# A change to a kernel

A Trainium2 kernel in raw Bass. Each change is traced through the code before it is run; then its result is given, and at the end why.

## The inputs

From the reference program:

~~~python
D_MODEL = 2048
BATCH = 1
SEQ = 256
DEPTH = 1
N_META = 16
SSM_WIDTH = D_MODEL // 2
SSM_GROUP = 16
SSM_GROUPS = SSM_WIDTH // SSM_GROUP
SSM_STATE = 64
DT_MIN = 1e-3
DT_MAX = 1e-1
HEAD_DIM = 128
N_HEADS = (D_MODEL // 2) // HEAD_DIM
N_KV_HEADS = 2
ATTN_WIDTH = N_HEADS * HEAD_DIM
KV_WIDTH = N_KV_HEADS * HEAD_DIM
WINDOW = 128
BLOCK = 128
N_BRANCH = 2
IN_COLS = SSM_WIDTH + ATTN_WIDTH + 2 * KV_WIDTH + N_BRANCH * D_MODEL
PEER_HEADS = 8
PEER_KEYS = 128
PEER_N_EXPERTS = PEER_KEYS * PEER_KEYS
PEER_QDIM = 256
PEER_TOPK = 16
PEER_TOKEN_BLOCK = 256
NORM_EPS = 1e-6
NEG_INF = -1e30
kernel_name = "hybrid_s5_swa_peer_encoder"
_drawn_inputs = setup_inputs
def setup_inputs(seed: int = 0) -> dict:
    key = jax.random.key(seed)
    ks = jax.random.split(key, 28)
    f32 = jnp.float32
    def nrm(k, shape, scale):
        return jax.random.normal(k, shape, f32) * scale
    G, P, C = SSM_GROUPS, SSM_STATE, SSM_GROUP
    n = jnp.arange(P, dtype=f32)
    return {
        "x": nrm(ks[0], (BATCH, SEQ, D_MODEL), 1.0),
        "meta_tokens": nrm(ks[1], (N_META, D_MODEL), 1.0),
        "norm_mix": 1.0 + nrm(ks[2], (DEPTH, D_MODEL), 0.05),
        "w_in": nrm(ks[3], (DEPTH, D_MODEL, IN_COLS), D_MODEL ** -0.5),
        "b_gate": nrm(ks[4], (DEPTH, N_BRANCH * D_MODEL), 0.02),
        "ssm_lam_re": -0.5 + nrm(ks[5], (DEPTH, 2, G, P), 0.01),
        "ssm_lam_im": math.pi * n + nrm(ks[6], (DEPTH, 2, G, P), 0.01),
        "ssm_log_dt": jax.random.uniform(ks[7], (DEPTH, 2, G), f32, math.log(DT_MIN), math.log(DT_MAX)),
        "ssm_b_re": nrm(ks[8], (DEPTH, 2, G, P, C), (2.0 * C) ** -0.5),
        "ssm_b_im": nrm(ks[9], (DEPTH, 2, G, P, C), (2.0 * C) ** -0.5),
        "ssm_c_re": nrm(ks[10], (DEPTH, 2, G, C, P), 0.5),
        "ssm_c_im": nrm(ks[11], (DEPTH, 2, G, C, P), 0.5),
        "ssm_d": nrm(ks[12], (DEPTH, SSM_WIDTH), 1.0),
        "ssm_w_glu": nrm(ks[13], (DEPTH, SSM_WIDTH, SSM_WIDTH), SSM_WIDTH ** -0.5),
        "ssm_b_glu": nrm(ks[14], (DEPTH, SSM_WIDTH), 0.02),
        "attn_sink": nrm(ks[15], (DEPTH, N_HEADS), 1.0),
        "w_proj_ssm": nrm(ks[16], (DEPTH, SSM_WIDTH, D_MODEL), SSM_WIDTH ** -0.5),
        "w_proj_attn": nrm(ks[17], (DEPTH, ATTN_WIDTH, D_MODEL), ATTN_WIDTH ** -0.5),
        "w_out": nrm(ks[18], (DEPTH, D_MODEL, D_MODEL), D_MODEL ** -0.5),
        "norm_ffn": 1.0 + nrm(ks[19], (DEPTH, D_MODEL), 0.05),
        "peer_w_q": nrm(ks[20], (DEPTH, D_MODEL, PEER_HEADS * PEER_QDIM), D_MODEL ** -0.5),
        "peer_k1": nrm(ks[21], (DEPTH, PEER_HEADS, PEER_KEYS, PEER_QDIM // 2), (PEER_QDIM // 2) ** -0.5),
        "peer_k2": nrm(ks[22], (DEPTH, PEER_HEADS, PEER_KEYS, PEER_QDIM // 2), (PEER_QDIM // 2) ** -0.5),
        "peer_u": nrm(ks[23], (DEPTH, PEER_N_EXPERTS, D_MODEL), D_MODEL ** -0.5),
        "peer_v": nrm(ks[24], (DEPTH, PEER_N_EXPERTS, D_MODEL), 0.5),
        "norm_final": 1.0 + nrm(ks[25], (D_MODEL,), 0.05),
    }
def setup_inputs(seed=0):
    import zlib
    import numpy as np
    out = dict(_drawn_inputs(seed))
    spreads = {}
    factors = {'b_gate': 5.237, 'ssm_lam_re': 6.799, 'ssm_b_glu': 5.101, 'attn_sink': 5.299}
    for name, (base, spread) in spreads.items():
        noise = np.random.default_rng([zlib.crc32(name.encode()), seed]).standard_normal(out[name].shape)
        drawn = base * np.exp(spread * noise) if base else spread * noise
        out[name] = __import__('jax').numpy.asarray(drawn.astype(out[name].dtype))
    for name, factor in factors.items():
        out[name] = (out[name] * factor).astype(out[name].dtype)
    return out
~~~

## The kernel

This version passes the check below. Parts that the changes do not touch are left out, as marked.

~~~python
from contextlib import ExitStack
import concourse.bass as bass
from concourse import mybir
import numpy as np
F32 = mybir.dt.float32
F32R = mybir.dt.float32r
U32 = mybir.dt.uint32
ALU = mybir.AluOpType
ACT = mybir.ActivationFunctionType
AX_X = mybir.AxisListType.X
P = 128
D = 2048
KT = D // P
META, SEQ = 16, 256
L = META + SEQ
TT = SEQ // P
SSM_W, GROUPS, GC, ST = 1024, 64, 16, 64
CT = SSM_W // P
NST = 2 * GROUPS * ST // P
SPC = NST // CT
HEADS, KVH, HD = 8, 2, 128
WINDOW = 128
GATES = 2 * D // P
PH, NK, TOPK = 8, 128, 16
EPS = 1e-6
RING = 4
# ... lines 27 to 31 left out
W_UK, W_V, W_Q, W_GATE, W_GLU, W_PROJ, W_OUT, W_PQ, W_END = 0, 10, 12, 20, 52, 56, 72, 88, 104
COLS, _at = {}, 0
for _name, _n in (("gmix", KT), ("bgate", GATES), ("dskip", CT), ("bglu", CT), ("sink", HEADS),
                  ("lam_re", NST), ("lam_im", NST), ("log_dt", NST), ("iota", L), ("ident", P),
                  ("alibi", TT * L), ("iota16", TOPK), ("gffn", KT)):
# ... lines 37 to 43 stand in the diff
        def sem(name):
            return top.enter_context(nc.semaphore(name))
        def sbt(stack, name, shape, dt=F32):
            return stack.enter_context(nc.sbuf_tensor(name, shape, dt))
        def over(*tensors):
            with ExitStack() as its:
                got = [sbt(its, name, shape, F32R) for name, shape in tensors]
            return got
        prm = sbt(top, "prm", [P, NPAR])
        low_ring, = over(("low_ring", [P, RING, D]))
# ... lines 54 to 62 left out
        magic = sbt(top, "magic", [P, 1])
        mix = ExitStack()
# ... lines 65 to 69 left out
        vr = sbt(mix, "vr", [P, TT, KVH * HD])
        ybL, = over(("ybL", [P, HEADS, SEQ]))
        ybT = sbt(mix, "ybT", [P, HEADS, SEQ])
        yT = sbt(mix, "yT", [P, CT, SEQ])
        wh3, = over(("wh3", [P, 2, D]))
        gates = sbt(mix, "gates", [P, GATES * SEQ])
        qT = sbt(mix, "qT", [P, 2, SEQ])
        uP, = over(("uP", [P, 2, 2, L]))
        pr = sbt(mix, "pr", [P, 2, L + 1])
# ... lines 79 to 85 stand in the diff
        cwt = sbt(mix, "cwt", [P, 2, SPC, 2, 32])
        pre = ExitStack()
# ... lines 88 to 104 stand in the diff
        post.close()
# ... lines 106 to 113 stand in the diff
        squares = [a[:, :, :].rearrange("p k t -> p (k t)") for a in (ybT, yT)]
        gt = gates[:, :].rearrange("p (b k t) -> p b k t", b=2, k=KT)
        exp_ = ExitStack()
        uv = sbt(exp_, "uv", [P, UV, 2, D])
# ... lines 118 to 120 left out
        gb = sbt(exp_, "gb", [P, 2, D])
# ... lines 122 to 124 left out
        kr = sbt(exp_, "kr", [P, 2 * NK])
# ... lines 126 to 137 left out
        ps = top.enter_context(nc.psum_tensor("ps", [P, 8, 512], F32))
# ... lines 139 to 141 left out
        ident = col("ident")
        iota = col("iota")
# ... lines 144 to 161 left out
        s_wdone = sem("s_wdone")
# ... lines 163 to 176 left out
        s_al = sem("s_al")
        s_bw = [sem("s_bw0"), sem("s_bw1")]
        s_cw = [sem("s_cw0"), sem("s_cw1")]
# ... lines 180 to 185 stand in the diff
        s_ab = sem("s_ab")
        s_gin = sem("s_gin")
        s_gst = sem("s_gst")
        s_oc, s_os = sem("s_oc"), sem("s_os")
        s_re = sem("s_re")
        s_y = sem("s_y")
        s_ye = sem("s_ye")
# ... lines 193 to 220 left out
        PPL = SPC
        PPC = SPC // 2
# ... lines 223 to 225 left out
        BODIES = CT // 2
        def behind(b, t, k):
            return (b, t - k) if t >= k else (b - 1, t - k + PPL)
        def place(t):
            return t // PPC, t % 2, t % PPC // 2
# ... lines 231 to 236 stand in the diff
            return halves[:, 4 + q, :]
        def gate_half(b, t, half):
            return 4 * b + (2 * t + half) // 4, (2 * t + half) % 4
        def flat(ap):
            return ap.rearrange("p a n -> p (a n)")
        @block.sync
        def _(sp):
            def load_weights(n0, i):
                for s in range(RING):
                    sp.wait_ge(s_wdone, n0 + s + 1 + RING * i)
# ... lines 247 to 249 left out
            sp.dma_start(xs[0:META, TT, :], meta).then_inc(s_x[TT], 16)
            for t in range(TT):
                sp.dma_start(xn[:, t, :], x[t * P:(t + 1) * P, :]).then_inc(s_x[t], 16)
            sp.dma_start(prm[:, :], par).then_inc(s_par, 16)
            with sp.Fori(0, W_GATE // RING) as i:
                load_weights(0, i)
            with sp.Fori(0, CT // 2) as b:
                for cc in range(2):
# ... lines 258 to 264 stand in the diff
            load_weights(W_GLU, 0)
            for t in range(TT):
                sp.dma_start(xn[:, t, :], x[t * P:(t + 1) * P, :]).then_inc(s_x[t], 16)
            with sp.Fori(1, (W_PQ - W_GLU) // RING + 1) as i:
                load_weights(W_GLU, i)
            sp.wait_ge(s_hs, 4 + TT * 4)
            sp.dma_start(keyt[:, :, :, :].rearrange("p h s n -> p (h s n)"), keys).then_inc(s_key, 16)
            sp.dma_start(gb[:, 0, :], gffn).then_inc(s_gbd, 16)
            sp.dma_start(gb[:, 1, :], gfin).then_inc(s_gfd, 16)
            with sp.Fori(0, (W_END - W_PQ) // RING - 1) as i:
                load_weights(W_PQ + RING, i)
            for t in range(TT):
                for c in range(2):
                    sp.wait_ge(s_fin, 2 * t + c + 1)
                    cols = slice(c * D // 2, (c + 1) * D // 2)
                    sp.dma_start(out[t * P:(t + 1) * P, cols], xn[:, t, cols]).then_inc(s_out, 16)
            sp.wait_ge(s_out, 2 * 16 * TT)
        @block.gpsimd
        def _(pool):
            pool.sem_inc(s_msum, 2)
            pool.wait_ge(s_high, 1)
            pool.tensor_tensor(low_ring[:, 0, :], ring[:, 0, :], high_slot(0), ALU.subtract).then_inc(s_first, 1)
# ... lines 287 to 319 left out
            for T in range(TT):
                with pool.Fori(0, PH // 2) as g:
                    for hh in range(2):
                        hd = T * PH + 2 * g + hh
                        pool.wait_ge(s_eid, hd + 1)
                        for j in range(TOPK):
                            m = hd * TOPK + j
                            s = j % UV
                            at = bass.IndirectOffsetOnAxis(ap=eid[:, hh, j:j + 1], axis=0)
# ... lines 329 to 335 left out
        def _(act):
# ... lines 337 to 404 left out
            def turns(b, t):
                n = PPL * b + t
                cc = t // PPC
                if t % PPC == 0:
                    act.wait_ge(s_scur, 2 * (2 * b + cc) + 2)
                act.wait_ge(s_ang, n + 1)
                at = units(t).start
# ... lines 412 to 433 stand in the diff
                act.wait_ge(s_oc, n + 1)
                act.wait_ge(s_os, n + 1)
                nc.scalar.activation(trig[:, s, 0, :, :], ang[:, s, :, :], ACT.Abs).then_inc(s_abs, 1)
                nc.scalar.activation(trig[:, s, 1, :, :], ang[:, s, :, :], ACT.Sin, scale=-TWO_PI).then_inc(s_trg, 1)
                act.wait_ge(s_abs, n + 1)
                nc.scalar.activation(trig[:, s, 0, :, :], trig[:, s, 0, :, :], ACT.Sin, scale=-TWO_PI,
                                     bias=halfpi[:, :]).then_inc(s_trg, 1)
            def gate(b, t):
                g = SPC * b + t
                act.wait_ge(s_wdone, RING + W_GATE + 1 + g)
# ... lines 444 to 455 stand in the diff
                        cos_sin(*behind(b, t, 1))
                    if t % PPC == 0:
# ... lines 458 to 476 stand in the diff
            nc.scalar.activation(ybH[:, :, :], ybT[:, :, :], ACT.Copy).then_inc(s_ybh, 1)
            act.wait_ge(s_gs, 2 + GATES)
            part = GATES * SEQ // CT
            for m in range(CT):
                if m % 2 == 0:
                    act.wait_ge(s_glu, m // 2 + 1)
                else:
                    act.wait_ge(s_wdone, RING + W_GLU + m // 2 + 1)
# ... lines 485 to 492 left out
            with act.Fori(0, KT // 4) as i:
                for q in range(4):
                    act.wait_ge(s_wdone, RING + W_PROJ + q + 1 + 4 * i)
                    high(W_PROJ + q + 2, i)
                    act.wait_ge(s_msum, 3 + q + 4 * i)
                    nc.scalar.activation(flat(mH[:, bass.ds(q + 4 * i, 1), :]), fresh[:, q, :], ACT.Copy).then_inc(s_mh, 1)
# ... lines 499 to 560 left out
            for T in range(TT):
# ... lines 562 to 572 left out
                                         accum_out=st[:, 4 + n:5 + n]).then_inc(s_fsq, 1)
                act.wait_ge(s_frt, 3 * T + 3)
# ... lines 575 to 581 stand in the diff
            dve.sem_inc(s_ang, 2)
            dve.sem_inc(s_ye, 2)
            dve.sem_inc(s_pm, 2)
            dve.sem_inc(s_hL, 4)
            dve.sem_inc(s_hs, 4)
            dve.sem_inc(s_dot, UV)
            n_v = [0]
            def step(ins):
                n_v[0] += 1
                ins.then_inc(s_v, 1)
                dve.wait_ge(s_v, n_v[0])
# ... lines 593 to 595 left out
            def low(n, i=0):
                dve.wait_ge(s_high, nth_high(n) + 1 + RING * i)
                nc.vector.tensor_tensor(low_ring[:, n % RING, :], ring[:, n % RING, :],
                                        high_slot(n), ALU.subtract).then_inc(s_low, 1)
            def discretise():
# ... lines 601 to 633 left out
                yield step(nc.vector.tensor_tensor(d[14], d[14], d[15], ALU.add))
# ... lines 635 to 637 left out
                yield step(nc.vector.tensor_tensor(d[16], d[16], d[17], ALU.add))
                yield step(nc.vector.tensor_tensor(d[16], d[16], d[14], ALU.mult))
                yield step(nc.vector.tensor_tensor(d[18], d[13], lre, ALU.mult))
                yield step(nc.vector.tensor_tensor(d[19], d[12], lim, ALU.mult))
# ... lines 642 to 648 stand in the diff
                yield step(ins)
            def rstd(dst, ss, v, root):
# ... lines 651 to 653 left out
                step(nc.vector.tensor_scalar(ss, ss, -0.5, 1.5, ALU.mult, ALU.add))
                step(nc.vector.tensor_tensor(dst, dst, ss, ALU.mult))
            def factors(a, b, g):
                dve.wait_ge(s_sq, 2 + g)
                nc.vector.tensor_scalar(st[:, 3 + a:3 + b], st[:, a:b], 1.0 / D, EPS, ALU.mult, ALU.add).then_inc(s_ms, 1)
# ... lines 659 to 663 left out
            dve.sem_inc(s_meta, 1)
# ... lines 665 to 688 left out
            def softmax_back(h, qb):
# ... lines 690 to 693 left out
                nc.vector.tensor_scalar(pr[:, qb, 0:L], pr[:, qb, 0:L], sm[:, qb, 2:3], None, ALU.mult).then_inc(s_pn, 1)
            def weights_T(h, qb):
                a = 2 * h + qb
                dve.wait_ge(s_pt, a + 1)
                nc.vector.tensor_copy(pT[0:META, qb, 0:P], ps[0:META, 2 + qb, 0:P]).then_inc(s_pT, 1)
# ... lines 699 to 712 left out
            dve.wait_ge(s_uk, 2 + W_V)
            def scalars(b, cc):
# ... lines 715 to 735 stand in the diff
                dve.wait_ge(s_tb, n + 1)
                nc.vector.scalar_tensor_tensor(ang[:, s, :, :], ang[:, s, :, :], MAGIC, tb[:, s, :, :],
                                               ALU.subtract, ALU.subtract).then_inc(s_ang, 1)
            def input_products(b, t):
                s, n = t % 2, PPL * b + t
# ... lines 741 to 749 stand in the diff
                n = PPL * b + t
                dve.wait_ge(s_ab, 2 * n + 4)
                nc.vector.tensor_tensor(pa[:, :, 0, :], pa[:, :, 0, :], pb[:, :, 0, :], ALU.add).then_inc(s_gin, 1)
                nc.vector.tensor_tensor(pa[:, :, 1, :], pa[:, :, 1, :], pb[:, :, 1, :], ALU.subtract).then_inc(s_gin, 1)
            def scans(b, t):
                n, cc = PPL * b + t, t // PPC
                at = units(t).start
# ... lines 757 to 785 stand in the diff
                if t >= 3 or not first:
                    real_parts(*behind(b, t, 3))
# ... lines 788 to 821 stand in the diff
            for m in range(CT):
                dve.wait_ge(s_sig, m + 1)
                nc.vector.tensor_tensor(fresh[:, m % 4, :], yT[:, m, :], qT[:, m % 2, :], ALU.mult).then_inc(s_gv, 1)
# ... lines 825 to 827 left out
                nc.vector.tensor_tensor(yaL[:, m, :], fresh[:, m % 4, :], yaH[:, m, :], ALU.subtract).then_inc(s_ya, 1)
# ... lines 829 to 831 left out
            with dve.Fori(0, KT // 4) as i:
                for q in range(4):
                    dve.wait_ge(s_wdone, RING + W_PROJ + 1 + q + 4 * i)
# ... lines 835 to 868 left out
            def select(hd, hh):
# ... lines 870 to 881 left out
                def rows(ap):
# ... lines 883 to 886 left out
                cf, of = cand[:, :, :].rearrange("p a b -> p (a b)"), oh[:, :, :].rearrange("p a b -> p (a b)")
# ... lines 888 to 931 left out
            for T in range(TT):
# ... lines 933 to 937 left out
                nc.vector.tensor_reduce(st[:, 10:11], st[:, 4:8], AX_X, ALU.add).then_inc(s_frt, 1)
                dve.wait_ge(s_frt, 3 * T + 2)
                nc.vector.tensor_scalar(st[:, 11:12], st[:, 10:11], 1.0 / D, EPS, ALU.mult, ALU.add).then_inc(s_frt, 1)
# ... lines 941 to 944 left out
                for c in range(2):
                    cols = slice(c * D // 2, (c + 1) * D // 2)
# ... lines 947 to 949 left out
        def _(pe):
            pe.sem_inc(s_wdone, RING)
            pe.sem_inc(s_bu, PPL)
# ... lines 953 to 958 stand in the diff
                w = wtile(n0, KT, P)
                for k in range(kts):
                    ins = nc.tensor.matmul(dst, w[:, block0 + k, :], rhs(k), start=(k == 0), stop=(k == kts - 1))
                return ins
            def split_product(dst, n0, xh, xl, ks=range(KT), block0=0, last=KT - 1):
# ... lines 964 to 1043 left out
            def half_gate(b, t, half):
# ... lines 1045 to 1054 left out
                ins.then_inc(*((s_wdone, 1) if half else (s_gh, 1)))
# ... lines 1056 to 1070 left out
            values(HEADS - 1, 1)
            pe.wait_ge(s_yb, 2 * HEADS)
            pe.wait_ge(s_pT, 4 * HEADS)
# ... lines 1074 to 1123 stand in the diff
                if t == 0:
                    state_inputs(*behind(BODIES, 0, 1))
                state_outputs(*behind(BODIES, t, 3))
                if t < LAG:
                    half_gate(*behind(BODIES, t, LAG), 1)
            pe.wait_ge(s_gel, 1)
            pe.wait_ge(s_ab, 2 + NST)
            for m in range(CT):
# ... lines 1132 to 1135 left out
                product(ps[:, 2 + m % 2, 0:SEQ], W_GLU + m // 2, lambda k: yT[:, k, :], kts=CT, block0=CT * (m % 2)
                        ).then_inc(*((s_glu, 1) if m % 2 == 0 else (s_wdone, 1)))
# ... lines 1138 to 1155 left out
            for c in range(4):
                pe.wait_ge(s_hs, 2 * c + 2)
                for g in range(4):
# ... lines 1159 to 1163 left out
                    for k in range(4 * g, 4 * g + 4):
                        for T in range(TT):
                            dst, rows = ps[:, 2 * ((c + 1) % 2) + T, :], slice(T * P, (T + 1) * P)
# ... lines 1167 to 1246 left out
def lay_out(a):
# ... lines 1248 to 1252 left out
    def rows(w, c):
# ... lines 1254 to 1270 left out
    bias = np.where(dist <= WINDOW, -dist, np.float32(-1e30)).astype(np.float32)
# ... lines 1272 to 1277 left out
        np.broadcast_to(np.arange(L, dtype=np.float32), (P, L)), np.eye(P, dtype=np.float32), alibi,
        np.broadcast_to(np.arange(TOPK, dtype=np.float32), (P, TOPK)), column(f("norm_ffn")[0], KT)], axis=1)
# ... lines 1280 to 1304 left out
~~~

## The check

Each version is built for the chip and then run in the instruction-level simulator with its race detector on. The run must end, and the outputs must be finite and agree with the reference within bounds. A version can fail by a data race, a semaphore race, a deadlock, NaN or inf, wrong values, a read of memory that it has not written, or a refusal by the build. The simulator fills memory that was never written with NaN and refuses most reads of bytes that still belong to an earlier tile.

## Change 1, to the kernel above

~~~diff
--- before.py
+++ after.py
@@ -37,7 +37,10 @@
     COLS[_name] = (_at, _at + _n)
     _at += _n
 NPAR = _at
-NSC = 6
+NSC = 11
+NSCUR = 9
+H2 = L // 2
+KEPT = SEQ // 2 + 1
 def build(nc, W, keys, par, bw, cw, meta, x, gffn, gfin, u_tab, v_tab, out):
     top = ExitStack()
     with top:
@@ -79,7 +82,9 @@
         pT = sbt(mix, "pT", [P, 2, 3 * P])
         sm = sbt(mix, "sm", [P, 2, 4])
         scal = sbt(mix, "scal", [P, CT, NSC, SPC])
-        scur = sbt(mix, "scur", [P, 2, NSC, SPC])
+        scur = sbt(mix, "scur", [P, 2, NSCUR, SPC])
+        acur = sbt(mix, "acur", [P, 2, SPC])
+        eye32 = sbt(mix, "eye32", [P, 32])
         ucur = sbt(mix, "ucur", [P, 2, L])
         bwL, = over(("bwL", [P, 2, 2, 2, P]))
         bwt = sbt(mix, "bwt", [P, 2, 2, 2, P])
@@ -88,17 +93,19 @@
         hL = sbt(pre, "hL", [P, KT, L], F32R)
         pre.close()
         scan = ExitStack()
-        bwH = sbt(scan, "bwH", [P, 2, 2, 2, P], F32R)
-        cp = sbt(scan, "cp", [P, 2, 2, SPC, 32])
+        bwH = sbt(scan, "bwH", [P, 2, 2, 2, 2, P], F32R)
+        abL = sbt(scan, "abL", [P, 2, 2, 2, P], F32R)
+        cp = sbt(scan, "cp", [P, 2, 2, SPC, 64])
         cs = sbt(scan, "cs", [P, 4, SPC, 32])
-        tb = sbt(scan, "tb", [P, 2, 2, L])
-        ang = sbt(scan, "ang", [P, 2, 2, L])
-        trig = sbt(scan, "trig", [P, 2, 2, 2, L])
-        pa = sbt(scan, "pa", [P, 2, 2, L])
-        pb = sbt(scan, "pb", [P, 2, 2, L])
+        kb = sbt(scan, "kb", [P, 2, 2, 32])
+        tb = sbt(scan, "tb", [P, 2, 2, H2])
+        ang = sbt(scan, "ang", [P, 2, 2, H2])
+        trig = sbt(scan, "trig", [P, 2, 2, 2, H2])
+        pa = sbt(scan, "pa", [P, 2, 2, H2])
+        pb = sbt(scan, "pb", [P, 2, 2, H2])
         scan.close()
         post = ExitStack()
-        gated = sbt(post, "gated", [P, 2, 2, SEQ])
+        gated = bwt[:, :, :, :, :].rearrange("p c d r s -> p c d (r s)")
         fresh = sbt(post, "fresh", [P, 4, SEQ])
         mL = sbt(post, "mL", [P, KT, SEQ], F32R)
         wh2 = sbt(post, "wh2", [P, 2, D], F32R)
@@ -106,8 +113,12 @@
         mix.close()
         h2f = hs2[:, :, :].rearrange("p t d -> p (t d)")
         def in_hs2(at):
-            return h2f[:, at * D:(at + 1) * D].rearrange("p (s u r t) -> p s u r t", s=2, u=2, r=2)
+            n = 8 * KEPT
+            return h2f[:, at * n:(at + 1) * n].rearrange("p (s u r t) -> p s u r t", s=2, u=2, r=2)
         oc, os_ = in_hs2(0), in_hs2(1)
+        bs = [a[:, :, :].rearrange("p a (r s) -> p a r s", r=2) for a in (vr, qT)]
+        am = h2f[:, 2064:3088].rearrange("p (k w j c) -> p k w j c", k=4, w=2, j=4)
+        ab = h2f[:, 3088:3600].rearrange("p (w r s) -> p w r s", w=2, r=2)
         lg = yT[:, :, :].rearrange("p k t -> p (k t)")[:, 0:2 * (L + 1)].rearrange("p (s t) -> p s t", s=2)
         disc = gates[:, 3 * D:3 * D + 24 * NST].rearrange("p (k n) -> p k n", k=24)
         xs = gates[:, 0:3 * D].rearrange("p (t d) -> p t d", t=3)
@@ -180,6 +191,9 @@
         s_scur, s_cpl = sem("s_scur"), sem("s_cpl")
         s_inH, s_inL = sem("s_inH"), sem("s_inL")
         s_cp = sem("s_cp")
+        s_bt, s_bs, s_at = sem("s_bt"), sem("s_bs"), sem("s_at")
+        s_acur, s_am, s_abm = sem("s_acur"), sem("s_am"), sem("s_abm")
+        s_kb, s_kbs, s_eye = sem("s_kb"), sem("s_kbs"), sem("s_eye")
         s_bu = sem("s_bu")
         s_tb, s_abs, s_trg = sem("s_tb"), sem("s_abs"), sem("s_trg")
         s_ang = sem("s_ang")
@@ -231,6 +245,8 @@
         def units(t):
             cc, way, jp = place(t)
             return slice(4 * jp + way, 4 * jp + way + 3, 2)
+        def after(b, t):
+            return (b, 1) if t < PPC else (b + 1, 0)
         def gate_hi(q):
             return halves[:, q, :]
         def gate_lo(q):
@@ -258,7 +274,7 @@
                     sp.wait_ge(s_bu, PPC * (2 * b + cc) + PPC)
                     sp.dma_start(bwt[:, cc, :, :, :].rearrange("p d r s -> p (d r s)"),
                                  bw[bass.ds(2 * b + cc, 1), :, :].rearrange("a p n -> (a p) n")).then_inc(s_bw[cc], 16)
-                    sp.wait_ge(s_cp, 2 * (2 * b + cc) + 2)
+                    sp.wait_ge(s_cpl, 8 * (2 * b + cc) + 8)
                     sp.dma_start(cwt[:, cc, :, :, :].rearrange("p i r c -> p (i r c)"),
                                  cw[bass.ds(2 * b + cc, 1), :, :].rearrange("a p n -> (a p) n")).then_inc(s_cw[cc], 16)
             sp.wait_ge(s_wdone, RING + W_GLU)
@@ -412,22 +428,27 @@
                 act.wait_ge(s_trg, 2 * n + 2)
                 for u in range(2):
                     turn = scur[:, cc, 0, at + 2 * u:at + 2 * u + 1]
-                    nc.scalar.activation(tb[:, t % 2, u, :], iota, ACT.Copy, scale=turn)
-                    ins = nc.scalar.activation(ang[:, t % 2, u, :], iota, ACT.Identity, scale=turn, bias=magic[:, :])
+                    nc.scalar.activation(tb[:, t % 2, u, :], iota[:, 0:H2], ACT.Copy, scale=turn)
+                    ins = nc.scalar.activation(ang[:, t % 2, u, :], iota[:, 0:H2], ACT.Identity, scale=turn, bias=magic[:, :])
                 ins.then_inc(s_tb, 1)
             def minus_high(b, t, half):
                 use, q = gate_half(b, t, half)
                 act.wait_ge(s_gc[q], 16 * use + 16)
                 nc.scalar.activation(gate_lo(q), gate_hi(q), ACT.Copy, scale=-1.0).then_inc(s_gn, 1)
-            def out_products(b, cc, k):
+            def input_rows(b, cc):
                 ct = 2 * b + cc
-                if k == 0:
-                    act.wait_ge(s_cw[cc], 16 * b + 16)
-                    act.wait_ge(s_cp, 2 * ct + 4)
-                c, co = ((0, 2), (1, 3), (0, 4), (1, 2))[k]
-                for i in range(SPC):
-                    ins = nc.scalar.activation(cs[:, k, i, :], cwt[:, cc, i, c, :], ACT.Copy, scale=scur[:, cc, co, i:i + 1])
-                ins.then_inc(s_cpl, 1)
+                act.wait_ge(s_bt, ct + 1)
+                act.wait_ge(s_kb, ct + 1)
+                nc.scalar.activation(bs[cc].rearrange("p d r s -> p (d r s)"), ps[:, 4, :], ACT.Copy).then_inc(s_bs, 1)
+            def take_y(b, cc):
+                ct = 2 * b + cc
+                act.wait_ge(s_y, PPC * ct + PPC + PPL)
+                for j in range(4):
+                    for q in range(2):
+                        at = 64 * (j % 2) + 32 * q
+                        ins = nc.scalar.activation(flat(yT[32 * j:32 * j + 32, bass.ds(ct, 1), q::2]),
+                                                   ps[at:at + 32, 6 + cc, KEPT * (j // 2) + q:KEPT * (j // 2) + q + SEQ // 2], ACT.Copy)
+                ins.then_inc(s_ye, 1)
             def cos_sin(b, t):
                 s, n = t % 2, PPL * b + t
                 act.wait_ge(s_ang, n + 3)
@@ -444,12 +465,18 @@
                 nc.scalar.activation(flat(gates_v[:, bass.ds(g, 1), :]), ps[:, t % 2, 0:SEQ], ACT.Identity,
                                      bias=prm[:, bass.ds(COLS["bgate"][0] + g, 1)]).then_inc(s_gs, 1)
             def inputs_high(b, cc):
+                ct = 2 * b + cc
+                act.wait_ge(s_bw[cc], 16 * b + 16)
+                act.wait_ge(s_bu, PPC * ct + PPC)
+                nc.scalar.activation(bwH[:, cc, 1, :, :, :].rearrange("p d r s -> p (d r s)"),
+                                     bwt[:, cc, :, :, :].rearrange("p d r s -> p (d r s)"), ACT.Copy).then_inc(s_inH, 1)
                 nc.scalar.activation(uP[:, cc, 0, :], ucur[:, cc, :], ACT.Copy).then_inc(s_inH, 1)
-                act.wait_ge(s_bw[cc], 16 * b + 16)
-                nc.scalar.activation(bwH[:, cc, :, :, :].rearrange("p d r s -> p (d r s)"),
-                                     bwt[:, cc, :, :, :].rearrange("p d r s -> p (d r s)"), ACT.Copy).then_inc(s_inH, 1)
-            def scan_body(b, first=False):
+                act.wait_ge(s_at, ct + 1)
+                nc.scalar.activation(bwH[:, cc, 0, :, :, :].rearrange("p d r s -> p (d r s)"), ps[:, 5, :], ACT.Copy).then_inc(s_inH, 1)
+            def scan_body(b, first=False, last=False):
                 for t in range(PPL):
+                    if first and t == 0:
+                        input_rows(b, 0)
                     turns(b, t)
                     if t >= 1 or not first:
                         minus_high(*behind(b, t, 1), 0)
@@ -458,19 +485,24 @@
                         inputs_high(b, t // PPC)
                     if t >= 1 or not first:
                         minus_high(*behind(b, t, 1), 1)
-                    if t % PPC < 2:
-                        for k in range(2):
-                            out_products(b, t // PPC, 2 * (t % PPC) + k)
+                    if t % PPC == 2 and not (last and t > PPC):
+                        input_rows(*after(b, t))
                     if t >= LAG + 1 or not first:
                         gate(*behind(b, t, LAG + 1))
+                    if t == PPL - 1:
+                        take_y(b, 0)
+                    if t == PPC - 1 and not first:
+                        take_y(b - 1, 1)
             scan_body(0, first=True)
-            with act.Fori(1, BODIES) as b:
+            with act.Fori(1, BODIES - 1) as b:
                 scan_body(b)
+            scan_body(BODIES - 1, last=True)
             minus_high(*behind(BODIES, 0, 1), 0)
             cos_sin(*behind(BODIES, 0, 1))
             minus_high(*behind(BODIES, 0, 1), 1)
             for t in range(LAG):
                 gate(*behind(BODIES, t, LAG + 1))
+            take_y(BODIES - 1, 1)
             act.wait_ge(s_ye, 2 + CT)
             nc.scalar.activation(yT[:, :, :], yT[:, :, :], ACT.Gelu_apprx_tanh).then_inc(s_gel, 1)
             gate(*behind(BODIES, LAG, LAG + 1))
@@ -575,7 +607,8 @@
                 nc.scalar.activation(st[:, 12:13], st[:, 11:12], ACT.Sqrt).then_inc(s_fsq, 1)
         @block.vector
         def _(dve):
-            dve.sem_inc(s_cp, 4)
+            dve.sem_inc(s_cpl, 16)
+            dve.sem_inc(s_kbs, 2)
             dve.sem_inc(s_ab, 2)
             dve.sem_inc(s_oc, 2)
             dve.sem_inc(s_os, 2)
@@ -642,7 +675,17 @@
                 yield step(nc.vector.tensor_tensor(d[18], d[18], d[19], ALU.subtract))
                 yield step(nc.vector.tensor_tensor(d[18], d[18], d[14], ALU.mult))
                 yield step(nc.vector.tensor_scalar(d[19], d[18], -1.0, None, ALU.mult))
-                for k, a in enumerate((4, 10, 16, 18, 19)):
+                yield step(nc.vector.tensor_scalar(d[8], d[4], 2.0, None, ALU.mult))
+                yield step(nc.vector.tensor_tensor(d[9], d[10], d[10], ALU.mult))
+                yield step(nc.vector.tensor_scalar(d[20], d[12], 1.0, None, ALU.add))
+                yield step(nc.vector.tensor_tensor(d[21], d[16], d[20], ALU.mult))
+                yield step(nc.vector.tensor_tensor(d[22], d[18], d[13], ALU.mult))
+                yield step(nc.vector.tensor_tensor(d[21], d[21], d[22], ALU.subtract))
+                yield step(nc.vector.tensor_tensor(d[22], d[16], d[13], ALU.mult))
+                yield step(nc.vector.tensor_tensor(d[23], d[18], d[20], ALU.mult))
+                yield step(nc.vector.tensor_tensor(d[22], d[22], d[23], ALU.add))
+                yield step(nc.vector.tensor_scalar(d[23], d[22], -1.0, None, ALU.mult))
+                for k, a in ((0, 8), (1, 9), (2, 16), (3, 18), (4, 19), (6, 21), (7, 22), (8, 23), (9, 20), (10, 13)):
                     nc.vector.tensor_copy(scal[:, :, k, :], d[a].rearrange("p (c i) -> p c i", i=SPC))
                 for i in range(SPC):
                     ins = nc.vector.tensor_copy(scal[:, :, 5, i], col("dskip"))
@@ -715,21 +758,68 @@
                 ct = 2 * b + cc
                 dve.wait_ge(s_ye, ct + 1)
                 nc.vector.tensor_copy(scur[:, cc].rearrange("p k i -> p (k i)"),
-                                      scal[:, bass.ds(ct, 1), :, :].rearrange("p a k i -> p (a k i)")).then_inc(s_scur, 1)
+                                      scal[:, bass.ds(ct, 1), 0:NSCUR, :].rearrange("p a k i -> p (a k i)")).then_inc(s_scur, 1)
                 nc.vector.tensor_copy(ucur[:, cc, :], flat(ukT[:, bass.ds(ct, 1), :])).then_inc(s_scur, 1)
                 dve.wait_ge(s_scur, 2 * ct + 2)
+            def four(ap):
+                return ap.rearrange("p (j w o) -> p w j o", w=2, o=1).broadcast_to([P, 2, 4, 32])
+            def stepped_inputs(b, cc):
+                ct = 2 * b + cc
+                if not (isinstance(ct, int) and ct == 0):
+                    dve.wait_ge(s_am, 4 * ct)
+                    dve.wait_ge(s_abm, 2 * ct)
+                    dve.wait_ge(s_at, ct)
+                nc.vector.tensor_copy(acur[:, :, :].rearrange("p k i -> p (k i)"),
+                                      scal[:, bass.ds(ct, 1), NSCUR:NSC, :].rearrange("p a k i -> p (a k i)")).then_inc(s_acur, 1)
+                dve.wait_ge(s_acur, ct + 1)
+                dve.wait_ge(s_bs, ct + 1)
+                for k, (r, c) in enumerate(((0, 0), (1, 1), (1, 0), (0, 1))):
+                    nc.vector.tensor_tensor(am[:, k], bs[cc][:, :, r, :].rearrange("p w (j c) -> p w j c", j=4),
+                                            four(acur[:, c, :]), ALU.mult).then_inc(s_am, 1)
+                dve.wait_ge(s_am, 4 * ct + 4)
+                for r, op in enumerate((ALU.subtract, ALU.add)):
+                    nc.vector.tensor_tensor(ab[:, :, r, :].rearrange("p w (j c) -> p w j c", j=4), am[:, 2 * r], am[:, 2 * r + 1], op
+                                            ).then_inc(s_abm, 1)
             def inputs_low(b, cc):
-                dve.wait_ge(s_inH, 2 * (2 * b + cc) + 2)
+                ct = 2 * b + cc
+                dve.wait_ge(s_inH, 3 * ct + 3)
                 nc.vector.tensor_tensor(uP[:, cc, 1, :], ucur[:, cc, :], uP[:, cc, 0, :], ALU.subtract).then_inc(s_inL, 1)
+                nc.vector.tensor_tensor(abL[:, cc, :, :, :].rearrange("p d r s -> p (d r s)"), ps[:, 5, :],
+                                        bwH[:, cc, 0, :, :, :].rearrange("p d r s -> p (d r s)"), ALU.subtract).then_inc(s_inL, 1)
                 nc.vector.tensor_tensor(bwL[:, cc, :, :, :].rearrange("p d r s -> p (d r s)"),
                                         bwt[:, cc, :, :, :].rearrange("p d r s -> p (d r s)"),
-                                        bwH[:, cc, :, :, :].rearrange("p d r s -> p (d r s)"), ALU.subtract).then_inc(s_inL, 1)
-            def out_matrices(b, cc):
+                                        bwH[:, cc, 1, :, :, :].rearrange("p d r s -> p (d r s)"), ALU.subtract).then_inc(s_inL, 1)
+            def out_products(b, cc, q):
                 ct = 2 * b + cc
-                dve.wait_ge(s_cpl, 4 * ct + 4)
-                dve.wait_ge(s_y, PPC * ct + PPC)
-                nc.vector.tensor_tensor(cp[:, cc, 0], cs[:, 0], cs[:, 1], ALU.subtract).then_inc(s_cp, 1)
-                nc.vector.tensor_tensor(cp[:, cc, 1], cs[:, 2], cs[:, 3], ALU.subtract).then_inc(s_cp, 1)
+                cre, cim = cwt[:, cc, :, 0, :], cwt[:, cc, :, 1, :]
+                kr, ki, kn = ((2, 3, 4), (6, 7, 8))[q]
+                def co(k):
+                    return scur[:, cc, k, :].rearrange("p (i o) -> p i o", o=1).broadcast_to([P, SPC, 32])
+                if q == 0:
+                    dve.wait_ge(s_cw[cc], 16 * b + 16)
+                    if not (isinstance(ct, int) and ct == 0):
+                        dve.wait_ge(s_cp, 8 * ct)
+                else:
+                    dve.wait_ge(s_cp, 8 * ct + 4)
+                for k, (c, of) in enumerate(((cre, kr), (cim, ki), (cre, kn), (cim, kr))):
+                    nc.vector.tensor_tensor(cs[:, k], c, co(of), ALU.mult).then_inc(s_cpl, 1)
+            def out_matrices(b, cc, q):
+                ct = 2 * b + cc
+                dve.wait_ge(s_cpl, 16 + 8 * ct + 4 * q + 4)
+                if q == 0:
+                    dve.wait_ge(s_y, PPC * ct + PPC)
+                for r in range(2):
+                    for way in range(2):
+                        at = 32 * (q if way else 1 - q)
+                        nc.vector.tensor_tensor(cp[:, cc, r, way::2, at:at + 32], cs[:, 2 * r, way::2, :], cs[:, 2 * r + 1, way::2, :],
+                                                ALU.subtract).then_inc(s_cp, 1)
+            def direct_terms(b, cc):
+                ct = 2 * b + cc
+                dve.wait_ge(s_kb, 2 + ct + 1)
+                dve.wait_ge(s_ye, ct + 1)
+                nc.vector.scalar_tensor_tensor(kb[:, cc, :, :], eye32[:, :].rearrange("p (o c) -> p o c", o=1).broadcast_to([P, 2, 32]),
+                                               scur[:, cc, 5, 0:1], ps[:, 4, 0:64].rearrange("p (w c) -> p w c", w=2), ALU.mult, ALU.add
+                                               ).then_inc(s_kbs, 1)
             def angles(b, t):
                 s, n = t % 2, PPL * b + t
                 dve.wait_ge(s_ang, n + 2)
@@ -741,9 +831,9 @@
                 dve.wait_ge(s_trg, 2 * n + 6)
                 dve.wait_ge(s_bu, n + 1 + PPL)
                 dve.wait_ge(s_os, n + 2)
-                bu = ps[:, 2:6, 0:L].rearrange("p (u r) t -> p u r t", u=2)
+                bu = ps[:, 2:4, 0:2 * H2].rearrange("p u (r t) -> p u r t", r=2)
                 def turn(k):
-                    return trig[:, s, k, :, :].rearrange("p u (o t) -> p u o t", o=1).broadcast_to([P, 2, 2, L])
+                    return trig[:, s, k, :, :].rearrange("p u (o t) -> p u o t", o=1).broadcast_to([P, 2, 2, H2])
                 nc.vector.tensor_tensor(pa[:, :, :, :], bu, turn(0), ALU.mult).then_inc(s_ab, 1)
                 nc.vector.tensor_tensor(pb[:, :, :, :], bu[:, :, ::-1, :], turn(1), ALU.mult).then_inc(s_ab, 1)
             def turned_inputs(b, t):
@@ -757,29 +847,24 @@
                 for k in range(2):
                     dve.wait_ge(s_gin, 2 * n + 1 + k)
                     for u in range(2):
-                        r = scur[:, cc, 1, at + 2 * u:at + 2 * u + 1].broadcast_to([P, L])
+                        r = scur[:, cc, 1, at + 2 * u:at + 2 * u + 1].broadcast_to([P, H2])
                         nc.vector.tensor_tensor_scan(pa[:, u, k, :], r, pa[:, u, k, :], 0.0, ALU.mult, ALU.add
                                                      ).then_inc(s_gst, 1)
             def turned_back(b, t):
-                s, n, kept = t % 2, PPL * b + t, slice(0, SEQ) if t % 2 else slice(META, L)
+                s, n = t % 2, PPL * b + t
+                kept, to = (slice(0, KEPT - 1), slice(1, KEPT)) if t % 2 else (slice(H2 - KEPT, H2), slice(0, KEPT))
                 dve.wait_ge(s_gst, 4 * n + 4)
                 dve.wait_ge(s_y, n - 1 + PPL)
                 def turn(k):
-                    return trig[:, s, k, :, kept].rearrange("p u (o t) -> p u o t", o=1).broadcast_to([P, 2, 2, SEQ])
-                nc.vector.tensor_tensor(oc[:, s], turn(0), pa[:, :, :, kept], ALU.mult).then_inc(s_oc, 1)
-                nc.vector.tensor_tensor(os_[:, s], turn(1), pa[:, :, :, kept], ALU.mult).then_inc(s_os, 1)
+                    return trig[:, s, k, :, kept].rearrange("p u (o t) -> p u o t", o=1).broadcast_to([P, 2, 2, kept.stop - kept.start])
+                nc.vector.tensor_tensor(oc[:, s, :, :, to], turn(0), pa[:, :, :, kept], ALU.mult).then_inc(s_oc, 1)
+                nc.vector.tensor_tensor(os_[:, s, :, :, to], turn(1), pa[:, :, :, kept], ALU.mult).then_inc(s_os, 1)
             def real_parts(b, t):
                 s, n = t % 2, PPL * b + t
                 dve.wait_ge(s_oc, n + 3)
                 dve.wait_ge(s_os, n + 3)
                 nc.vector.tensor_tensor(oc[:, s, :, 0, :], oc[:, s, :, 0, :], os_[:, s, :, 1, :], ALU.subtract
                                         ).then_inc(s_re, 1)
-            def take_y(b, cc):
-                ct = 2 * b + cc
-                dve.wait_ge(s_y, PPC * ct + PPC + PPL)
-                nc.vector.scalar_tensor_tensor(flat(yT[:, bass.ds(ct, 1), :]), ucur[:, cc, META:L],
-                                               scur[:, cc, 5, 0:1], ps[:, 6 + cc, 0:SEQ], ALU.mult, ALU.add
-                                               ).then_inc(s_ye, 1)
             def pair(b, t, first=False):
                 if t >= 2 or not first:
                     input_products(*behind(b, t, 2))
@@ -788,34 +873,47 @@
                 if t >= 2 or not first:
                     turned_inputs(*behind(b, t, 2))
                     scans(*behind(b, t, 2))
-            def scan_body(b, first=False):
+            def scan_body(b, first=False, last=False):
                 for t in range(PPL):
+                    cc = t // PPC
                     if t % PPC == 0:
-                        scalars(b, t // PPC)
+                        scalars(b, cc)
                         if first and t == 0:
+                            stepped_inputs(b, 0)
                             angles(b, t)
                             inputs_low(b, 0)
                     pair(b, t, first)
-                    if t == PPL - 1:
-                        take_y(b, 0)
-                    if t == PPC - 1 and not first:
-                        take_y(b - 1, 1)
                     if not (first and t == 0):
                         angles(b, t)
                     if t >= 2 or not first:
                         turned_back(*behind(b, t, 2))
-                    if t % PPC == 0 and not (first and t == 0):
-                        inputs_low(b, t // PPC)
-                    if t % PPC == 2:
-                        out_matrices(b, t // PPC)
+                    if t % PPC == 0:
+                        if not (first and t == 0):
+                            inputs_low(b, cc)
+                        out_products(b, cc, 0)
+                    elif t % PPC == 1:
+                        out_matrices(b, cc, 0)
+                        out_products(b, cc, 1)
+                    elif t % PPC == 2:
+                        out_matrices(b, cc, 1)
+                        if not (last and cc):
+                            stepped_inputs(*after(b, t))
+                    else:
+                        direct_terms(b, cc)
+            dve.wait_ge(s_wdone, RING + W_GATE)
+            for j in range(4):
+                nc.vector.tensor_copy(eye32[32 * j:32 * j + 32, :], ident[32 * j:32 * j + 32, 32 * j:32 * j + 32]).then_inc(s_eye, 1)
+            for a in (oc, os_):
+                nc.vector.memset(a[:, 1, :, :, 0:1], 0.0).then_inc(s_eye, 1)
+            dve.wait_ge(s_eye, 6)
             scan_body(0, first=True)
-            with dve.Fori(1, BODIES) as b:
+            with dve.Fori(1, BODIES - 1) as b:
                 scan_body(b)
+            scan_body(BODIES - 1, last=True)
             for t in range(2):
                 pair(BODIES, t)
                 turned_back(*behind(BODIES, t, 2))
             real_parts(*behind(BODIES, 2, 3))
-            take_y(BODIES - 1, 1)
             dve.wait_ge(s_ybh, 1)
             nc.vector.tensor_tensor(ybL[:, :, :], ybT[:, :, :], ybH[:, :, :], ALU.subtract).then_inc(s_ybl, 1)
             dve.wait_ge(s_gel, 1)
@@ -953,6 +1051,7 @@
             pe.sem_inc(s_y, PPL)
             pe.sem_inc(s_ex, UV)
             pe.sem_inc(s_gh, 2)
+            pe.sem_inc(s_kb, 2)
             def weights_in(n0, i=0):
                 pe.wait_ge(s_w[n0 % RING], 16 * (nth_load(n0) + 1) + 16 * i)
             def product(dst, n0, rhs, kts=KT, block0=0):
@@ -1074,50 +1173,107 @@
             pe.wait_ge(s_qT[0], HEADS // 2 + 1)
             pe.wait_ge(s_qT[1], HEADS // 2 + 1)
             pe.wait_ge(s_hf, 1)
+            def input_turns(b, cc):
+                ct = 2 * b + cc
+                pe.wait_ge(s_bw[cc], 16 * b + 16)
+                pe.wait_ge(s_kbs, ct + 1)
+                if not (isinstance(ct, int) and ct == 0):
+                    pe.wait_ge(s_bs, ct)
+                for way in range(2):
+                    for r in range(2):
+                        at = (2 * way + r) * P
+                        ins = nc.tensor.transpose(ps[:, 4, at:at + P], bwt[:, cc, way, r, :], ident)
+                ins.then_inc(s_bt, 1)
+            def stepped_turns(b, cc):
+                ct = 2 * b + cc
+                pe.wait_ge(s_abm, 2 * ct + 2)
+                if not (isinstance(ct, int) and ct == 0):
+                    pe.wait_ge(s_inL, 3 * ct)
+                for way in range(2):
+                    for r in range(2):
+                        at = (2 * way + r) * P
+                        ins = nc.tensor.transpose(ps[:, 5, at:at + P], ab[:, way, r, :], ident)
+                ins.then_inc(s_at, 1)
+            def direct_terms(b, cc, last=False):
+                ct = 2 * b + cc
+                pe.wait_ge(s_cp, 8 * ct + 8)
+                pe.wait_ge(s_bs, ct + (1 if last else 2))
+                for way in range(2):
+                    for r in range(2):
+                        for j in range(4):
+                            at = 0 if way else 32
+                            ins = nc.tensor.matmul(ps[32 * j:32 * j + 32, 4, 32 * way:32 * way + 32], bs[cc][:, way, r, 32 * j:32 * j + 32],
+                                                   cp[:, cc, r, 2 * j + way, at:at + 32], start=(r == 0), stop=(r == 1))
+                ins.then_inc(s_kb, 1)
             def state_inputs(b, t):
                 n = PPL * b + t
                 cc, way, jp = place(t)
                 if t % PPC == 0:
-                    pe.wait_ge(s_inL, 2 * (2 * b + cc) + 2)
+                    pe.wait_ge(s_inL, 3 * (2 * b + cc) + 3)
                 pe.wait_ge(s_ab, 2 * n + 2)
                 for r in range(2):
-                    for part in range(3):
-                        for u in range(2):
-                            rows = slice(32 * (2 * jp + u), 32 * (2 * jp + u) + 32)
-                            w = (bwL if part == 2 else bwH)[rows, cc, way, r, :]
-                            x = uP[rows, cc, part % 2, :]
-                            if way:
-                                x = x[:, L - 1::-1]
-                            ins = nc.tensor.matmul(ps[:, 2 + 2 * u + r, 0:L], w, x, start=(part == 0), stop=(part == 2))
+                    for odd in range(2):
+                        for part in range(3):
+                            for u in range(2):
+                                rows = slice(32 * (2 * jp + u), 32 * (2 * jp + u) + 32)
+                                if part < 2:
+                                    w = bwH[rows, cc, odd, way, r, :]
+                                else:
+                                    w = (bwL if odd else abL)[rows, cc, way, r, :]
+                                x = uP[rows, cc, part % 2, :]
+                                x = x[:, L - 1 - odd::-2] if way else x[:, odd::2]
+                                ins = nc.tensor.matmul(ps[:, 2 + u, r * H2:(r + 1) * H2], w, x, start=(odd == 0 and part == 0),
+                                                       stop=(odd == 1 and part == 2))
                 ins.then_inc(s_bu, 1)
             def state_outputs(b, t):
                 s, n = t % 2, PPL * b + t
                 cc, way, jp = place(t)
                 pe.wait_ge(s_re, n + 1)
                 if t % PPC == 0:
-                    pe.wait_ge(s_cp, 2 * (2 * b + cc) + 6)
+                    pe.wait_ge(s_cp, 8 * (2 * b + cc) + 8)
                     pe.wait_ge(s_ye, 2 * b + cc + 1)
+                if t % PPC == 1:
+                    pe.wait_ge(s_kbs, 2 + 2 * b + cc + 1)
                 for k, got in enumerate((oc[:, s, :, 0, :], oc[:, s, :, 1, :], os_[:, s, :, 0, :])):
                     for u in range(2):
                         j = 2 * jp + u
-                        rhs = got[:, u, SEQ - 1::-1] if way else got[:, u, :]
-                        ins = nc.tensor.matmul(ps[32 * j:32 * j + 32, 6 + cc, 0:SEQ], cp[:, cc, min(k, 1), 2 * j + way, :], rhs,
+                        rhs = got[:, u, KEPT - 1::-1] if way else got[:, u, :]
+                        ins = nc.tensor.matmul(ps[64 * u:64 * u + 64, 6 + cc, KEPT * jp:KEPT * (jp + 1)],
+                                               cp[:, cc, min(k, 1), 2 * j + way, :], rhs,
                                                start=(way == 0 and k == 0), stop=(way == 1 and k == 2))
+                    if way and k == 0:
+                        for q in range(2):
+                            for u in range(2):
+                                rows = slice(32 * (2 * jp + u), 32 * (2 * jp + u) + 32)
+                                at = 64 * u + 32 * q
+                                nc.tensor.matmul(ps[at:at + 32, 6 + cc, KEPT * jp + q:KEPT * jp + q + SEQ // 2], kb[rows, cc, q, :],
+                                                 ucur[rows, cc, META + q::2], start=False, stop=False)
                 ins.then_inc(s_y, 1)
-            def scan_body(b, first=False):
+            def scan_body(b, first=False, last=False):
                 for t in range(PPL):
+                    cc = t // PPC
+                    if first and t == 0:
+                        input_turns(b, 0)
+                        stepped_turns(b, 0)
                     gated_now = t >= LAG or not first
                     if gated_now:
                         half_gate(*behind(b, t, LAG), 0)
                     if t >= 1 or not first:
                         state_inputs(*behind(b, t, 1))
+                    if t % PPC == 1 and not (last and cc):
+                        input_turns(*after(b, t))
+                    if t % PPC == 3:
+                        direct_terms(b, cc, last and cc == 1)
+                        if not (last and cc):
+                            stepped_turns(*after(b, t))
                     if t >= 3 or not first:
                         state_outputs(*behind(b, t, 3))
                     if gated_now:
                         half_gate(*behind(b, t, LAG), 1)
             scan_body(0, first=True)
-            with pe.Fori(1, BODIES) as b:
+            with pe.Fori(1, BODIES - 1) as b:
                 scan_body(b)
+            scan_body(BODIES - 1, last=True)
             for t in range(3):
                 if t < LAG:
                     half_gate(*behind(BODIES, t, LAG), 0)
~~~

### Trace

1. Hunks in order.
- Constants: NSC=11, NSCUR=9, H2=136, KEPT=129.
- Buffers: scur grows; acur, eye32, abL and kb are new; bwH and cp double; tb, ang, trig, pa and pb halve; gated becomes a view of bwt.
- Views: oc/os_ shrink to 1032 floats in hs2; bs lies on vr/qT; am and ab are in hs2.
- Nine semaphores, `after`, and the cwt reload wait (s_cpl).
- ACT: half-length turns, input_rows, take_y; out_products leaves.
- DVE: pre-increments, squared coefficients, stepped_inputs, three-part inputs_low, out_products, out_matrices, direct_terms, eye32 and memsets.
- PE: transposes into banks 4 and 5, direct terms in bank 4, state inputs in banks 2 and 3, 64-row outputs in banks 6 and 7.
- The last body is peeled: Fori(1,3).

2. Algebra of stepping by two. Forward, `x[:, odd::2]` with abL/bwH[0] at odd=0 and B at odd=1 gives a·B·u(2k)+B·u(2k+1), so step k holds time 2k+1. Backward, `x[:, L-1-odd::-2]` starts at 271 and 270, so step k holds time 270-2k. Each has 136 entries. `d[8]`=2·turn and `d[9]`=radius² match. d[12] is used with d[13] in f's numerator as a-1, so d[20]=d[12]+1 is Re a; d[21], d[22] and d[23] are Re(fa), Im(fa) and -Im(fa). Consistent.

3. Are the kept columns aligned? Forward `slice(7,136)` has 129 entries, times 15+2i. An even token 16+2m needs a·h(15+2m), column m; an odd token 17+2m needs column m+1. Backward entries 1..128 hold 272-2i; reversed, column c is time 16+2c, with the zero at c=128. Even token: column m; odd token: a·h(18+2m), column m+1. take_y reads `KEPT*(j//2)+q` for 128 columns, which agrees.

4. Which half of cp? `at = 32 * (q if way else 1 - q)`: forward f goes to 32 (odd rows), fa to 0; backward f to 0, fa to 32. direct_terms takes `at = 0 if way else 32`, the f half in both ways. Forward CfB belongs to even tokens, kb index 0; backward to odd, index 1; each also gets D·eye. Every token gets D once. Signs: cp[1]=cre·(-fi)-cim·fr=-Im(Cf), as oc[1] and os_[0] need.

5. Unwritten bytes? oc[:,1,...,0] and the os_ twin get their zeros from the memsets; turned_back writes 1:129 there. Way equals s=t%2, so slot 1 is always backward, and real_parts writes 0-0. s_eye counts 4+2=6, the waited value. cp is filled in both halves for both ways.

6. Views: oc ends at 1032, os_ at 2064, am at 3088, ab at 3600, below 4096. Who used hs2 before the memset is left out; the printed guard is `dve.wait_ge(s_wdone, RING + W_GATE)`. PE reads vr and qT for attention before input_turns, and the Trainium skill has matmuls completing in program order, so ACT's overwrite of bs after s_bt is ordered.

7. Space. Scan is 8+4+8+4+0.5 KiB plus 4·2176+4352 bytes, about 37.3 KiB; before it was 37.5. Post was 40 KiB, now 36. Persistent growth is 1280+192+64+128=1664 bytes, less than the 2.7 KiB saved in the overlay maximum. fresh, mL and wh2 move down 4 KiB within the overlay, onto bwH, abL, cp, cs, kb, tb, ang, trig, pa and pb; the visible fresh write is after s_sig, behind Gelu and s_ye.

8. Bank 4. turns(2) needs `s_kbs >= 3`: 2+direct(0). direct(ct) waits s_bs>=ct+2, so ACT has copied turns(ct+1). At the end direct(7) has no turns(8) before it; does DVE's read for ct=6 still run? PE's state_outputs for ct=6, t%4=1, waited s_kbs>=9 earlier, at t=4 of the last body. Closed. input_rows(ct) waits s_kb>=ct+1, i.e. direct(ct-2) finished with bs[cc].

9. Bank 5. stepped_turns(ct) waits s_inL>=3ct, after both ACT's copy and DVE's subtract of ct-1. DVE reads only after s_inH>=3ct+3, three increments per ct, so ACT and DVE do not meet there.

10. cs, cp, cwt. s_cp rises 8 per ct with no pre-increment; PE waits 8ct+8. q=0 waits 8ct, q=1 waits 8ct+4, so cs is free each time. s_cpl starts at 16; SP waits 8ct+8, meaning the products of ct-2. out_matrices waits s_y>=4ct+4: outputs of ct-2. bwt reload waits s_bu 4ct+4, behind all three readers of ct-2.

11. take_y moved to ACT; waits that go with it: bank 6+cc is reused when s_ye>=ct+1, two pre-increments plus take_y(ct-2). ucur is now read by PE, and scalars(ct+2) waits the same count. kb's overwrite waits it as well. Mixed s_ye increments come from DVE at the start and ACT later, the ACT ones behind PE waits on the former.

12. Deadlock. For ct: PE turns(ct+1) at t=1, ACT input_rows at t=2, DVE stepped_inputs at t=2, PE direct and stepped_turns at t=3, DVE direct_terms at t=3, ACT inputs_high at the next t=0. DVE t=2 issues angles first, so ACT is not starved. PE state_inputs at t=3 needs products done in DVE's pair at t=3, before its direct_terms. ACT take_y(b,0) at t=7 needs PE's state_outputs at t=6; take_y(b-1,1) at t=3 needs PE t=2; scalars at t=4 needs that. The start also runs: input_rows(0) needs input_turns(0), whose own waits are met by bw and pre-increments. No cycle.

13. PSUM accumulation. state_inputs starts r=1 in a bank where r=0 is complete; only bits clear. State outputs at jp=1 clear bits after jp=0 has stopped. The kb matmuls come after way 0 wrote all 129 columns, so they add.

14. Row tiles: the kb products of u=0 and u=1 use different row tiles and the same bank, at quadrants 0, 64, 32, 96 (at=64u+32q). The Trainium skill measured the collision for one bank and quadrant, but quotes AWS more strictly, per bank. Neighbours are full-height matmuls. Distinct quadrants make a refusal unlikely, not impossible.

15. Operands. `four(...)` gives three free dimensions, within the vector layout; only one PSUM input per DVE instruction. take_y shifts partitions in blocks of 32. `scal[:, bass.ds(ct, 1), 0:NSCUR, :]` merges a size-one axis of stride 88 over 72 elements; whether the builder objects is not visible, though the axis has one entry.

16. Weighing: no printed line gives a fault. Riskiest is the new bank 4 hand-over, closed by `pe.wait_ge(s_kbs, ct + 1)` and `pe.wait_ge(s_bs, ct + (1 if last else 2))`, with the `s_kbs` wait of state_outputs before the last direct write. Residual doubt lies in the kb row tiles and in hs2's earlier use. The forecast is a pass.

Verdict before the run: it passes the check (chance of passing: 76 in 100).

### Result

The version passed the check. It also gave the right result on a Trainium2 chip.

## Why change 1 passed

A near version failed with a data race:

~~~text
PsumBankConflict: PSUM bank conflict (core 0): PE WRITE(ps) and the earlier DVE READ(ps) both use PSUM bank 4, partitions 0-31, and nothing orders them: the earlier instruction is DVE instruction #853 and engine PE is only synchronized with DVE instructions through #843.
[cut]
~~~

From that version to this one:

~~~diff
--- before.py
+++ after.py
@@ -1275,7 +1275,4 @@
                 scan_body(b)
             scan_body(BODIES - 1, last=True)
-            scan_body(0, first=True)
-            with pe.Fori(1, BODIES) as b:
-                scan_body(b)
             for t in range(3):
                 if t < LAG:
~~~

PSUM bank 4 passes between PE, ACT and DVE, so it could most easily have broken. Inside the loop, `input_turns` waits on `pe.wait_ge(s_kbs, ct + 1)`, and `direct_terms` on `s_bs`. For the last hand-over, DVE's read for ct=6 lifts `s_kbs` to 9, which PE awaits in `state_outputs` before writing `direct_terms` for ct=7. DVE's read of that one lifts it to 10, which PE awaits only in the tail, at `state_outputs(*behind(BODIES, t, 3))` with t=0.

The near version still had a second `scan_body(0, first=True)` and an old `Fori(1, BODIES)` after the peeled body. Its first call repeats `input_turns(b, 0)` with ct=0: `s_kbs` need only be 1, which was met long before, and the `s_bs` wait is skipped. The transposes then write bank 4 before the tail's wait. The message reports a PE write against DVE read #853, with PE synchronized only through #843; the numbers fit these transposes and DVE's `direct_terms` for ct=7. PE's furthest-reaching printed wait on DVE before them, in `state_outputs` at t=7, is for `real_parts` of DVE's t=7. From there DVE issues two `turned_inputs`, four `scans`, one `angles`, two `turned_back` and then `direct_terms`, the tenth instruction after it.

The deciding rule, from the message and the PSUM skill page, is that two engines on one bank and quadrant must be ordered. In this version the waits rise with ct, and each body runs once.

The trace in hindsight. The forecast was right. Step 8 decided it: the bank 4 counts, with `s_kbs >= 3` for ct=2 and 9 before the last direct write, recount correctly. Step 8 stops at DVE's read for ct=6, however. The read for ct=7, which the near version exposed, is ordered by the tail's wait for 10, and the trace never says so. Step 2's reading of d[12] as a-1, step 6's earlier use of hs2 and step 7's later use of fresh rest on left-out lines. The result settles the merge doubt in step 15, and the row-tile doubt in step 14 for this kernel: the checker accepted it and the chip gave the right result.

To carry over. When a loop is peeled into first, middle and last bodies, check that each engine runs every body once, because waits counted from iteration zero are already met on a second pass and no longer order PSUM writes. Then follow the last read of each bank to the wait that precedes its next writer.
